# A change to a kernel

A Trainium2 kernel in Tile. Each change is traced through the code before it is run; then its result is given, and at the end why.

## The inputs

From the reference program:

~~~python
D_MODEL = 1024
BATCH = 1
SEQ = 256
DEPTH = 2
GRID_W = 64
CTX_LEN = 256
N_EVEN = (DEPTH + 1) // 2
N_ODD = DEPTH // 2
HEAD_DIM = 64
MIX_WIDTH = D_MODEL
HALF_MIX = MIX_WIDTH // 2
Q_BLOCK = 128
ROPE_THETA = 10000.0
EPS = 1e-6
N_MOD = 6
LRU_WIDTH = HALF_MIX
LRU_BLOCKS = LRU_WIDTH // HEAD_DIM
LRU_BLOCK_SIZE = LRU_WIDTH // LRU_BLOCKS
LRU_CONV = 4
LRU_C = 8.0
GQA_Q_HEADS = HALF_MIX // HEAD_DIM
GQA_KV_HEADS = 2
AB_IN = 2 * LRU_WIDTH + (GQA_Q_HEADS + 2 * GQA_KV_HEADS) * HEAD_DIM
HY_WIDTH = HALF_MIX
HY_ORDER = 2
HY_CONV = 3
HY_BANDS = 16
HY_POS_DIM = 1 + 2 * HY_BANDS
HY_FILTER_HIDDEN = 64
HY_TARGET = 1e-2
HY_FAST_PCT = 0.3
HY_SLOW_PCT = 1.5
HY_MIN_DECAY = math.log(HY_TARGET) / HY_SLOW_PCT
HY_MAX_DECAY = math.log(HY_TARGET) / HY_FAST_PCT
HY_SHIFT = 0.05
MLA_HEADS = HALF_MIX // HEAD_DIM
MLA_Q_RANK = D_MODEL // 4
MLA_KV_RANK = D_MODEL // 8
MLA_NOPE = HEAD_DIM
MLA_ROPE = HEAD_DIM // 2
MLA_V = HEAD_DIM
MLA_QK = MLA_NOPE + MLA_ROPE
D_FF = 2816
~~~

The reference program's inputs, by name, type and shape:

~~~text
x: float32 [1, 256, 1024]
c: float32 [1, 1024]
ctx: float32 [1, 256, 1024]
c_ctx: float32 [1024]
mod_w: float32 [2, 1024, 6144]
mod_b: float32 [2, 6144]
norm1_g: float32 [2, 1024]
norm2_g: float32 [2, 1024]
ab_w_in: float32 [1, 1024, 1792]
ab_w_out: float32 [1, 1024, 1024]
lru_conv_w: float32 [1, 4, 512]
lru_conv_b: float32 [1, 512]
lru_w_a: float32 [1, 2, 8, 64, 64]
lru_b_a: float32 [1, 2, 8, 64]
lru_w_x: float32 [1, 2, 8, 64, 64]
lru_b_x: float32 [1, 2, 8, 64]
lru_lambda: float32 [1, 2, 512]
gqa_q_norm: float32 [1, 64]
gqa_k_norm: float32 [1, 64]
ffn_w1: float32 [1, 1024, 2816]
ffn_w3: float32 [1, 1024, 2816]
ffn_w2: float32 [1, 2816, 1024]
cd_w_in: float32 [1, 1024, 1952]
cd_w_out: float32 [1, 1024, 1024]
hy_conv_w: float32 [1, 3, 1536]
hy_conv_b: float32 [1, 1536]
hy_filt_w1: float32 [1, 33, 64]
hy_filt_b1: float32 [1, 64]
hy_filt_w2: float32 [1, 64, 64]
hy_filt_b2: float32 [1, 64]
hy_filt_w3: float32 [1, 64, 2048]
hy_sin_freq: float32 [1, 64]
hy_skip: float32 [1, 2, 512]
mla_q_a_norm: float32 [1, 256]
mla_q_b: float32 [1, 256, 768]
mla_kv_a_norm: float32 [1, 128]
mla_kv_b: float32 [1, 128, 1024]
mla_q_norm: float32 [1, 96]
mla_k_norm: float32 [1, 96]
moe_router: float32 [1, 1024, 8]
moe_w1: float32 [1, 8, 1024, 3584]
moe_w3: float32 [1, 8, 1024, 3584]
moe_w2: float32 [1, 8, 3584, 1024]
~~~

## The kernel

This version passes the check below. Parts that the changes do not touch are left out, as marked.

~~~python
import math
from contextlib import ExitStack
import numpy as np
import concourse.bass as bass
import concourse.tile as tile
from concourse import mybir
from concourse.masks import make_identity
F32 = mybir.dt.float32
F32R = mybir.dt.float32r
I32 = mybir.dt.int32
U32 = mybir.dt.uint32
AF = mybir.ActivationFunctionType
OP = mybir.AluOpType
# ... lines 14 to 16 left out
KD = 8
S = 256
T = 512
W = 2048
DFF = 2816
NE = 8
# ... lines 23 to 46 left out
def _packs():
    where, count = {}, {}
    for n, bl in BLOCKS.items():
        for e in range(NE if n[:3] == 'moe' else 1):
# ... lines 51 to 56 left out
def host_arrays(inp):
# ... lines 58 to 63 left out
    a['par'] = np.ascontiguousarray(np.concatenate([g[n].reshape(-1, 128) for n, _ in _COLS], 0).T)
# ... lines 65 to 84 left out
    for (n, cols), m in COUNT.items():
        a[f'{n}_{cols}'] = np.empty((m * 128, cols), f)
    for (n, e, c0, w, k0, k1), ((_, cols), i) in WHERE.items():
        src = (g[n][0][e] if n[:3] == 'moe' else g[n][0])[k0 * 128:k1 * 128, c0:c0 + w]
        a[f'{n}_{cols}'][i * 128:(i + 1) * 128].reshape(128, k1 - k0, w)[:] = src.reshape(k1 - k0, 128, w).transpose(1, 0, 2)
# ... lines 90 to 97 left out
    cm, sm = angles(32)
    rope = np.concatenate([cg, sg, cm, sm], 1).astype(f)
    a['rope'] = np.ascontiguousarray(rope.reshape(2, 128, 96).transpose(1, 0, 2)).reshape(128, 192)
    t = np.arange(S, dtype=f)[:, None]
    tn = t / f(S - 1)
    bands = np.linspace(1e-4, 15, 16, dtype=f)
    ang = (f(2.0 * math.pi) * t * bands / f(S)).astype(f)
    z = np.concatenate([tn, np.cos(ang), -np.sin(ang)], -1).astype(f)
    zt = np.zeros((64, S), f)
    zt[:33] = z.T
    a['zt'] = zt
    dl = np.abs(np.linspace(math.log(1e-2) / 1.5, math.log(1e-2) / 0.3, 512, dtype=f))
    a['win'] = (np.exp(-tn * dl) + f(0.05)).astype(f)
    th = 2.0 * math.pi * (np.arange(S)[None, :] + 0.5) / 512.0 * np.arange(S)[:, None]
    c, s = np.cos(th).astype(f), np.sin(th).astype(f)
    a['dft'] = np.stack([m.reshape(2, 128, S).transpose(1, 0, 2) for m in (c, s, c.T, s.T)], 1).reshape(128, 2048).copy()
    return a
def program(tc, a, out):
    nc = tc.nc
    V, A, P, TE = nc.vector, nc.scalar, nc.gpsimd, nc.tensor
    uid = [0]
    def nm(s):
        uid[0] += 1
        return f"{s}_{uid[0]}"
    ctx = ExitStack()
    top = ctx.enter_context(tc.tile_pool(name="top", bufs=1))
    wp = ctx.enter_context(tc.tile_pool(name="wp", bufs=1))
    nw = ctx.enter_context(tc.tile_pool(name="nw", bufs=2))
    ps = ctx.enter_context(tc.tile_pool(name="ps", bufs=1, space=PSUM))
# ... lines 127 to 133 stand in the diff
        return ps.tile([128, 2, 512], F32, name=nm("p2"), tag="s2", bufs=2)
    class Halves:
        def __init__(self, tiles, rows, c):
            self.rows = -(-rows // len(tiles))
# ... lines 138 to 143 stand in the diff
            self.done = 0
        def want(self, src, n, split=True, shape=None):
            self.todo.append((src, n, split, shape))
        def pair(self, n):
            return [[wp.tile([128, W // 2], F32R, name=nm(tag), tag=tag, bufs=2 * NH) for _ in range(n)] for tag in ("whi", "wlo")]
        def load(self, r):
            src, n, split, shape = self.todo[self.pos[0]]
            src = src() if callable(src) else src
            if len(r.shape) == 3:
                nc.sync.dma_start(r, src.rearrange("p (j c) -> p j c", c=S))
            elif self.pos[0] >= len(self.todo) - TAIL[0]:
                v, w = [x.rearrange("p (j c) -> p j c", j=shape[0]) for x in (r[:, :n], src)]
                for j in range(shape[0]):
                    nc.sync.dma_start(v[:, j], w[:, j])
            else:
                nc.sync.dma_start(r[:, :n], src)
            self.raw[self.pos[0]] = r
            self.pos[0] += 1
        def load_to(self, j):
            while self.pos[0] <= min(j, len(self.todo) - 1) and self.slots is None:
                self.load(wp.tile([128, W], F32, name=nm("raw"), tag="raw", bufs=NR))
        def fill(self):
            self.lows()
            while self.slots and self.pos[0] < len(self.todo):
                make, held, until = self.slots[0]
                if until is not None and self.pos[0] > until:
                    self.slots.pop(0)
                elif held >= self.pos[1] or (held >= self.done and not self.todo[held][2]):
                    return
                else:
                    self.slots.pop(0)
                    self.slots.append([make, self.pos[0], until])
                    self.load(make())
        def split_to(self, j, lows=True):
            while self.pos[1] <= min(j, len(self.todo) - 1):
                i = self.pos[1]
                self.load_to(i)
                self.fill()
                src, n, split, shape = self.todo[i]
                r = self.raw.pop(i)
                if split:
                    hn = n // min(shape[0], 2)
                    hi, lo = self.other.pop(i, lambda: self.pair(n // hn))()
                    def part(x, a, b):
                        return x[:, a:b] if len(x.shape) == 2 else x[:, a // S:b // S, :]
                    def like(x):
                        return x if len(r.shape) == 2 else x.rearrange("p (j c) -> p j c", c=S)
                    m = TAIL[1].get(len(self.todo) - i, 1)
                    for q in [(a, b) for b in range(m) for a in range(n // hn)]:
                        a, b = q[1] * hn // m, (q[1] + 1) * hn // m
                        h, l = [like(x[q[0]][:, a:b]) for x in (hi, lo)]
                        c = part(r, q[0] * hn + a, q[0] * hn + b)
                        x = A.activation(h, c, AF.Copy)
                        if self.pin:
                            tc.keep_in_program_order(x)
                        self.rest.append((l, c, h, P if (len(self.todo) - i, q[0] + 2 * q[1]) in TAIL[2] else self.low))
                    self.parts[i] = (hi, lo)
                else:
                    self.parts[i] = r
                self.pos[1] += 1
            if lows:
                self.lows()
        def lows(self):
            for l, r, h, low in self.rest:
                x = low.tensor_tensor(l, r, h.bitcast(F32), op=OP.subtract)
                if self.pin:
                    tc.keep_in_program_order(x)
            self.rest = []
        def take(self, la=None):
            la = LA if la is None else la
            i = self.pos[2]
            self.pos[2] += 1
            self.split_to(i + la)
            self.load_to(i + la + NR)
# ... lines 218 to 223 stand in the diff
    ws = Stream()
    want, take, load_to = ws.want, ws.take, ws.load_to
    def colblk(w, c0, n, k0=0, k1=8, e=0):
        (_, cols), i = WHERE[w, e, c0, n, k0, k1]
        return a[f'{w}_{cols}'][i * 128:(i + 1) * 128, :], cols, True, (k1 - k0, n)
    want(a['dft'], W, True, (8, 256))
    FLOW0 = 't + x0 dc t kv t t t t w0 x1 g0 t g1 k e1 t q0 e0 w1 r0 s0 q1 t s1 t B0 t t g3 g2 n0 + n1 F F F G2 L L V F t L V e2 F L V e3 V G3 F r2 L F F V L L L V s2 t F o0 s3 - gl V F L V V t F o1 F L V o2 t F L L V o3 t F t V t t F L L F L V V V t L V'.split()
    seen = set()
    for x in FLOW0:
        b = {'x0': 0, 'x1': 256, 'kv': 1536, 'q0': 1024, 'q1': 1280, 'G0': 512, 'G1': 512, 'G2': 768, 'G3': 768, 'B0': 512, 'B1': 768}.get(x)
        if b is not None and b not in seen:
            seen.add(b)
            want(*colblk('ab_w_in', b, 256))
    for c0 in range(0, 1024, 256):
        want(*colblk('ab_w_out', c0, 256))
    for m0, mn in FFN_PARTS:
        for b in range(mn // 2):
            want(*colblk('ffn_w1', (m0 + 2 * b) * 128, 256))
            want(*colblk('ffn_w3', (m0 + 2 * b) * 128, 256))
        for c0 in range(0, 1024, 256):
            want(*colblk('ffn_w2', c0, 256, m0, m0 + mn))
    for k0 in (0, 4):
        want(*colblk('cd_w_in', 1536, 416, k0, k0 + 4))
    FLOW = '+ l0 t t h0 h1 l1 t h2 l2 t h3 l3 Q2 h4 U Q3 h5 K0 K1 t t t K2 h6 K3 h7 t h8 h9 P h10 t h11 t t t D c a c c a a a c c a c c a a a a c c'.split()
    seen = set()
    for x in FLOW:
        b = x if x[0] != 'h' else f'h{int(x[1:]) // 2}'
        b = b[0] if b[0] in 'QKD' else b
        if b in seen:
            continue
        seen.add(b)
        if b[0] == 'h':
            want(*colblk('cd_w_in', 256 * int(b[1:]), 256))
        elif b == 'Q':
            want(*colblk('mla_q_b', 0, 768, 0, 2))
        elif b == 'K':
            want(*colblk('mla_kv_b', 0, 1024, 0, 1))
        elif b == 'D':
# ... lines 262 to 270 stand in the diff
                for fs in ([(0, 1), (2, 3), (4, 5), (6,)] if small else [(f,) for f in range(7)])]
    moe_w = {n: a[f'{n}_{W}'].rearrange("(e b p) c -> e b p c", e=NE, p=128) for n in ('moe_w1', 'moe_w3', 'moe_w2')}
    def moe_entries(st, units, static):
        def block(n, x, b, small, shape):
            def src():
                if x in static:
                    return moe_w[n][static[x], b]
                return moe_w[n][bass.ds(which[x], 1), b].rearrange("o p c -> (o p) c")
            st.want(src, W, not small, shape)
        for n in range(len(units) + 1):
            if n < len(units):
                x, small, fs = units[n][:3]
                for w in ('moe_w1', 'moe_w3'):
                    for k in range(2):
                        for f in fs:
                            block(w, x, 2 * f + k, small, (4, 512))
            if n:
                x, small, fs = units[n - 1][:3]
                for f in fs:
                    for k in range(2):
                        block('moe_w2', x, 2 * f + k, small, (2, 1024))
    UNITS = units_of(SEQ)
    moe_entries(ws, UNITS, {0: 0})
    par = top.tile([128, NCOL], F32, name="par")
    nc.sync.dma_start(par, a['par'])
    hx = ExitStack()
    mq = hx.enter_context(tc.tile_pool(name="mq", bufs=1))
    hp = hx.enter_context(tc.tile_pool(name="hp", bufs=8))
    fp = ExitStack()
    fpool = fp.enter_context(tc.tile_pool(name="fpool", bufs=1))
# ... lines 301 to 315 left out
    P.memset(ones, 1.0)
    epsb = top.tile([128, 1], F32, name="epsb")
    P.memset(epsb, EPS)
    sc = nw.tile([128, KD, 32], F32, name="sc", tag="sc", bufs=1)
    P.memset(sc, 0.0)
    A.activation(sc[:, :, 0], col('c', 0, 8), AF.Silu)
    A.activation(sc[:, :, 1], col('c_ctx', 0, 8), AF.Silu)
    modc = top.tile([128, 2, 2, 48], F32, name="modc")
    stg = nw.tile([128, 256], F32, name="stg", tag="stg", bufs=1)
# ... lines 325 to 338 left out
    def mod_load(j):
        while mst[0] <= min(j, mst[3] - 1):
            l, g, k = mods[mst[0]]
            pool, tag, b, half = (rings[mst[0] % len(rings)] + (0,))[:4]
            if half:
                if half == 1:
                    mwide[0] = pool.tile([128, W], F32, name=nm("rm"), tag=tag, bufs=b)
                r = mwide[0][:, (half - 1) * 1024:half * 1024]
# ... lines 347 to 351 left out
    def tick(n=1, end=True):
        for _ in range(n):
# ... lines 354 to 356 left out
            if k == 0:
                mst[2] = bank("t")
            r = mraw.pop(j)
            for i in range(4):
                TE.matmul(mst[2][32 * i:32 * i + 32, :256], sc[:, k, :], r[:, i * 256:(i + 1) * 256],
# ... lines 362 to 365 left out
    def tick_end():
        l, g, k = mods[mst[1] - 1]
        A.activation(stg, mst[2][:, :256], AF.Copy)
        q = mst[2][:, 256:]
        for b in range(2):
            TE.transpose(q[:, b * 128:(b + 1) * 128], stg[:, b * 128:(b + 1) * 128], ident)
# ... lines 372 to 382 left out
        return nw.tile([128, T], F32, name=nm("sa"), tag="sa", bufs=1)
    def norm_sq(sa, k, c0=0, c1=T):
        q = sa if k == 0 else nw.tile([128, T], F32, name=nm("sq"), tag="sq", bufs=3)
        A.activation(q[:, c0:c1], xT[:, k, c0:c1], AF.Square)
        if k:
            V.tensor_tensor(sa[:, c0:c1], sa[:, c0:c1], q[:, c0:c1], op=OP.add)
# ... lines 389 to 394 left out
    def rsqrt_dve(p, n, width):
# ... lines 396 to 398 left out
        V.tensor_scalar(y.bitcast(I32), x.bitcast(I32), -0.5, float(0x5f3759df), op0=OP.mult, op1=OP.add)
        for _ in range(3):
# ... lines 401 to 407 left out
    def busy(n, w, p):
        w = w.bitcast(F32)
        for _ in range(n // 3):
# ... lines 411 to 413 left out
    def norm_sums(sa):
        pc = bank()
        TE.matmul(pc, ones, sa, start=True, stop=True)
# ... lines 417 to 438 left out
    def hilo(hi, lo, src):
        A.activation(hi, src, AF.Copy)
        V.tensor_tensor(lo, src, hi.bitcast(F32), op=OP.subtract)
    def norm_apply(pb, l, n, k, hi, lo, s):
# ... lines 443 to 447 left out
        return lambda: V.scalar_tensor_tensor(lo, z, sh, hi.bitcast(F32), op0=OP.add, op1=OP.subtract)
# ... lines 449 to 455 left out
    def mm3(p, wh, wl, xh, xl, first, last):
        TE.matmul(p, wh, xh, start=first, stop=False)
        TE.matmul(p, wh, xl, start=False, stop=False)
        TE.matmul(p, wl, xh, start=False, stop=last)
# ... lines 460 to 464 left out
    rings[:] = [(fpool, "rm", 5)] * 5 + [(mq, "rm", 2)] * 2 + [(wp, "raw", NR, h) for h in (1, 2)] + [(wp, t, 2 * NH) for t in ("whi", "wlo") for _ in range(2)]
# ... lines 466 to 468 left out
    for hf in range(4):
        nc.sync.dma_start(xT[:, 2 * hf:2 * hf + 2], a['xt'][hf * 256:hf * 256 + 256].rearrange("(j p) t -> p j t", p=128))
# ... lines 471 to 475 left out
    def sin_layer(p, bcol):
# ... lines 477 to 480 left out
        V.tensor_scalar(n, n, 12582912.0, None, op0=OP.subtract)
        c1, c2 = 6.28125, 0.0019350051879882812
        c3 = 2.0 * math.pi - c1 - c2
        for c in (c1, c2, c3):
# ... lines 485 to 488 left out
    def filt(o):
# ... lines 490 to 496 left out
        P.memset(fil[0:1, 0, 1, :], 0.0)
# ... lines 498 to 501 left out
    def spectrum(o, im, fil):
        fh = fpool.tile([128, 2, 512], F32R, name=nm("fh"), tag="fh", bufs=2)
        fl = fpool.tile([128, 2, 512], F32R, name=nm("fl"), tag="fl", bufs=2)
        fs = fpool.tile([128, 2, 512], F32, name=nm("fs"), tag="fs", bufs=1)
        if im:
            V.tensor_tensor(fs, fil[:, :, 1, :], fil[:, :, 0, :], op=OP.subtract)
        else:
            (V if o else P).tensor_tensor(fs, fil[:, :, 1, :], fil[:, :, 0, :], op=OP.add)
        A.activation(fh, fs, AF.Copy)
        V.tensor_tensor(fl, fs, fh.bitcast(F32), op=OP.subtract)
# ... lines 512 to 525 left out
    def spectra0():
        for o in range(2):
            for im in range(2):
                for _ in spectrum(o, im, fils[o]):
# ... lines 530 to 533 left out
    BEGIN = 'M a t t b t t D A N t t t t s s s t t t s s B t s s t t s t t'.split()
    if BEGIN[0] == 'M':
        begin.enter_context(tc.manual_schedule(engines={mybir.EngineType.PE}))
    for x in BEGIN[1:]:
# ... lines 538 to 545 left out
        elif x in 'ab':
            p = bank()
# ... lines 548 to 564 left out
    for _ in quarters:
# ... lines 566 to 570 left out
    def cols_fm(evac, x, blocks=(0, 1)):
        for b in blocks:
            bh, bl = take()
            pp = [bank() for _ in range(2)]
# ... lines 575 to 585 left out
        V.tensor_tensor(e, lam, x, op=OP.min)
        A.activation(e, e, AF.Exp)
        V.tensor_scalar(s2, e, 2.0, None, op0=OP.add)
        V.reciprocal(r, s2)
        V.tensor_tensor(e, e, r, op=OP.mult)
        V.tensor_tensor(s2, e, e, op=OP.mult)
# ... lines 592 to 595 left out
        V.tensor_tensor(r, r, e, op=OP.mult)
        V.tensor_scalar(x, x, 0.0, None, op0=OP.max)
        V.scalar_tensor_tensor(nsp, r, 2.0, x, op0=OP.mult, op1=OP.add)
        V.tensor_scalar(nsp, nsp, 8.0, None, op0=OP.mult)
        V.tensor_scalar(nnsp, nsp, -1.0, None, op0=OP.mult)
    xr = mp.tile([128, 4, 2, 260], F32, name="xr", tag="xg")
    P.memset(xr[:, :, :, 0:2], 0.0)
    P.memset(xr[:, :, :, 258:260], 0.0)
# ... lines 604 to 624 left out
    def head_norm(p, nh, g):
# ... lines 626 to 638 left out
        for t in range(2, 4):
# ... lines 640 to 646 left out
            V.tensor_tensor(o1, o1, tm[0], op=OP.subtract)
# ... lines 648 to 651 left out
    def k_side(p):
        A.activation(vv, p[:, :, 128:], AF.Copy)
        kn = head_norm(p, 2, 64)
        for g in range(2):
            q = bank()
# ... lines 657 to 661 left out
    def q_side(p, b):
        qn = head_norm(p, 4, 0)
        for i in range(2):
            q = bank()
            for t in range(4):
                TE.transpose(q[:, t * 128:(t + 1) * 128], qn[t][:, 2 * i:2 * i + 2, :], ident)
            for s in range(2):
# ... lines 669 to 671 left out
                V.tensor_tensor(x[lo], q[hi], x[hi].bitcast(F32), op=OP.subtract)
# ... lines 673 to 681 left out
    def gates(m):
        for ty, dst in ((0, rr), (1, ii)):
            dst[m] = lw()
            for d in range(2):
                p = bank()
# ... lines 687 to 697 left out
        V.scalar_tensor_tensor(tt[m], a2, 1.0, tt[m], op0=OP.add, op1=OP.mult)
# ... lines 699 to 701 left out
    def scans(m):
        (P if m > 1 else V).tensor_tensor(ii[m], ii[m], tt[m], op=OP.mult)
        hf, hb = tt[m][:, 0, :], tt[m][:, 1, :]
        V.tensor_tensor_scan(hf, rr[m][:, 0, :], ii[m][:, 0, :], 0.0, op0=OP.mult, op1=OP.add)
        c0 = lambda t: t[m][:, 1, S - 1::-1]
        c1 = lambda t: t[m][:, 1, T - 1:S - 1:-1]
        V.tensor_tensor_scan(c0(tt), c0(rr), c0(ii), 0.0, op0=OP.mult, op1=OP.add)
        V.tensor_tensor_scan(c1(tt), c1(rr), c1(ii), hb[:, 0:1], op0=OP.mult, op1=OP.add)
        (P if m > 1 else V).tensor_tensor(u[:, m, :], hf, hb, op=OP.add)
# ... lines 711 to 716 left out
    def lru_out(m, gate):
        hf = u[:, m, :]
        P.tensor_tensor(hf, hf, gate[:, m, :], op=OP.mult)
        y[m] = (hp.tile([128, T], F32R, name=nm("hhi"), tag="hhi"), hp.tile([128, T], F32R, name=nm("hlo"), tag="hlo"))
        A.activation(y[m][0], hf, AF.Copy)
        P.tensor_tensor(y[m][1], hf, y[m][0].bitcast(F32), op=OP.subtract)
# ... lines 723 to 729 left out
    def gate_cols(m):
# ... lines 731 to 735 left out
        p = bank("t")
# ... lines 737 to 753 left out
        V.tensor_scalar(nmx, nmx, scale, None, op0=OP.mult)
# ... lines 755 to 761 left out
    def flip(pe, nk, pool):
        pt = pool()
        for s in range(2):
            p = bank()
# ... lines 766 to 777 left out
    def attention(its, keys, scores, scale, pool, last):
# ... lines 779 to 785 left out
        def values(n):
            po[0] = last(n, its[n], pt.pop(n), po[0])
        po = [None]
        def rest():
# ... lines 790 to 798 left out
        return front, turn, values, rest
    its = [(pr, qt) for pr in range(4) for qt in range(4)]
    keys0 = lambda qt: 2 if qt < 2 else 4
    def last0(n, i, pt, po):
        pr, qt = i
        if qt == 0:
            po = bank()
# ... lines 806 to 810 left out
    front, turn, values, _ = attention(its, keys0, scores, 0.125, w4, last0)
    pq, cnt = {}, {'F': 0, 'L': 0, 'V': 0}
    for x in FLOW0:
# ... lines 814 to 827 left out
        elif x in '+-':
            ws.low = P if x == '+' else V
# ... lines 830 to 879 left out
    ws.low = V
    pn = norm_begin()
    ws.other[ws.pos[2] + 5] = lambda: [[x[:, :1024], x[:, 1024:]] for x in [wide(t).rearrange("p a b -> p (a b)") for t in ("ah", "al")]]
# ... lines 883 to 897 left out
    first = [take(0), take(0)]
    h = []
    for m0, mn in FFN_PARTS:
        act = []
        for b in range(mn // 2):
            if m0 + b == 0:
                p1, p3 = [bank(), bank()], bank2()
                h.append(norm_pair(pb, 0, 1, 0))
                for k in range(KD):
                    if k + 1 < KD:
                        h.append(norm_pair(pb, 0, 1, k + 1))
                    for (bh, bl), pq in zip(first, (p1, (p3[:, 0, :], p3[:, 1, :]))):
# ... lines 910 to 912 left out
                ws.split_to(ws.pos[2])
                order.close()
            else:
                bh, bl = take()
                p1 = [bank(), bank()]
# ... lines 918 to 923 left out
            for m in range(2):
                c = slice(m * 128, m * 128 + 128)
                s = ap.tile([128, T], F32, name=nm("fs"), tag="fs", bufs=2)
# ... lines 927 to 938 left out
        for b in range(4):
            bh, bl = take()
            for m in range(2):
                c = slice(m * 128, m * 128 + 128)
                d = 2 * b + m
                p = bank()
# ... lines 945 to 963 left out
    hl_p = ctx.enter_context(tc.tile_pool(name="hl_p", bufs=1))
# ... lines 965 to 978 left out
    pz2 = [bank2() for _ in range(2)]
    pz = [pz2[t // 2][:, t % 2, :] for t in range(4)]
    norm_mix(0)
    for k in range(KD):
# ... lines 983 to 986 left out
        if k == 3:
            ws.split_to(ws.pos[2])
# ... lines 989 to 993 left out
    ws.split_to(ws.pos[2])
# ... lines 995 to 1014 left out
    def rotate(o1, o2, x1, x2, c1, s2, s1, c2, shape):
        tm = lp.tile([128, 2, 8, 16], F32, name=nm("tm"), tag="rt", bufs=1)
        ta, tb = [tm[:, i, :shape] if shape > 1 else tm[:, i, 0] for i in range(2)]
        V.tensor_tensor(ta, x2, s2, op=OP.mult)
        V.tensor_tensor(tb, x1, s1, op=OP.mult)
        V.tensor_tensor(o1, x1, c1, op=OP.mult)
        V.tensor_tensor(o2, x2, c2, op=OP.mult)
        V.tensor_tensor(o1, o1, ta, op=OP.subtract)
        V.tensor_tensor(o2, o2, tb, op=OP.add)
    def low(t):
# ... lines 1025 to 1043 left out
        pt = bank()
# ... lines 1045 to 1051 left out
    def heads_T(x, dst, t, g):
        for hf in range(2):
            p = bank()
            for i in range(4):
                TE.transpose(p[:96, i * 128:(i + 1) * 128], x[:, 4 * hf + i, :], ident)
            o = dst[:96, 4 * hf:4 * hf + 4, t * 128:(t + 1) * 128]
# ... lines 1058 to 1100 left out
    def hy(j):
# ... lines 1102 to 1105 left out
        p = bank()
# ... lines 1107 to 1112 left out
    def tok_major(x, evac):
        for t in range(2):
            p = bank()
# ... lines 1116 to 1119 left out
    def spectra(o, fc, u):
        hs = cp.tile([128, 2, 512], F32, name=nm("hs"), tag="zc", bufs=2)
        nc.gpsimd.dma_start(hs, hsd[:, o, :, fc])
        pr, pi = bank(), bank()
# ... lines 1124 to 1130 left out
        V.tensor_tensor(t1, t1, t2, op=OP.add)
        V.tensor_tensor(t3, pi, hs[:, 0, :], op=OP.mult)
        V.tensor_tensor(t4, pr, hs[:, 1, :], op=OP.mult)
        V.tensor_tensor(t3, t3, t4, op=OP.subtract)
# ... lines 1135 to 1141 left out
    def inverse(o, fc, res, yy):
        for q, (ph, pl) in enumerate(res):
            ih, il = dft[0][:, 4 + 2 * q + fc, :], dft[1][:, 4 + 2 * q + fc, :]
            first, last = fc == 0 and q == 0, fc == 1 and q == 1
            if o == 0:
                for t in range(2):
                    c = slice(t * 128, t * 128 + 128)
                    mm3(yy[:, t, :], ih[:, c], il[:, c], ph, pl, first, last)
            else:
                for m in range(4):
                    c = slice(m * 128, m * 128 + 128)
                    d = yy[:, m // 2, (m % 2) * S:(m % 2) * S + S]
                    st = first and m % 2 == 0
                    TE.matmul(d, ph[:, c], ih, start=st, stop=False, skip_group_check=True)
                    TE.matmul(d, ph[:, c], il, start=False, stop=False, skip_group_check=True)
                    TE.matmul(d, pl[:, c], ih, start=False, stop=last, skip_group_check=True)
# ... lines 1158 to 1187 left out
    def last1(n, i, pt, po):
        pr, qt = i
        if qt == 0:
            po = bank()
# ... lines 1192 to 1199 left out
    front, _, _, rest = attention(its, lambda qt: 4, scores1, 96.0 ** -0.5, w4, last1)
    first_u, fronts, dft, bw, attn = [], 0, [], {}, rest()
    for x in FLOW:
        k, n = x[0], int(x[1:] or 0)
        if x in '+-':
            ws.low = P if x == '+' else V
# ... lines 1206 to 1211 left out
        elif k == 'D':
# ... lines 1213 to 1215 left out
            V.tensor_tensor(dft[1], draw.rearrange("p (j c) -> p j c", j=8), dft[0].bitcast(F32), op=OP.subtract)
# ... lines 1217 to 1219 left out
        elif k == 'P':
# ... lines 1221 to 1232 left out
    for _ in hyc:
        pass
    cx.close()
    ws.low = V
    er = ctx.enter_context(tc.tile_pool(name="er", bufs=1, reuse_waits="tile", side="right"))
    n0 = ws.pos[2] + 4
    def slot_wp():
        return wp.tile([128, W], F32, name=nm("raw"), tag="raw", bufs=NR)
    def slot_ep():
        return er.tile([128, W], F32, name=nm("raw"), tag="raw", bufs=NE_)
    def spare(pool, tag):
        return lambda: pool.tile([128, W], F32, name=nm("raw"), tag=tag, bufs=1)
    ws.slots = ([[spare(hl_p, "r2"), -1, None]] + [[slot_ep, -1, None] for _ in range(NE_)] + [[spare(er, "y"), -1, n0 + LY]]
                + [[slot_wp, ws.pos[0] - i, None] for i in (2, 1)])
    ws.fill()
    for _ in attn:
        pass
    l1.close()
    ep = ctx.enter_context(tc.tile_pool(name="ep", bufs=1, reuse_waits="tile"))
    mod_ring([(ep, t, 1, h) for t in ("h20", "h21", "r0", "r1") for h in (1, 2)], 96)
    h2T = ep.tile([128, KD, S], F32, name="h2T", tag="xe")
    ws.slots[0:0] = [[lambda: xT[:, :, 0:S], -1, n0 + LA_]]
    ws.fill()
    pn = norm_begin()
    for b in range(4):
        bh, bl = take(1 if b < 3 else 0)
        for m in range(2):
            d = 2 * b + m
            p = bank()
            for k in range(KD):
                c = slice(m * 128, m * 128 + 128)
                mm3(p[:, :S], bh[:, k, c], bl[:, k, c], y[k][0], y[k][1], k == 0, k == KD - 1)
            if d < KD - 1:
                resid1(1, 0, d, p[:, :S], 0)
                norm_sq(pn, d, S, T)
        if b == 2:
            ws.low = P
            ws.split_to(n0)
            ws.low = V
            warm_sqrt()
        if b == 2:
            ws.pin = True
    ws.slots[0:0] = [[spare(p, t), -1, None] for p, t in ((hl_p, "hl0"), (hl_p, "hl1"), (ep, "r0"), (ep, "r1"))]
    ws.fill()
    order = ExitStack()
    order.enter_context(tc.manual_schedule(engines=ENGINES))
    T0, T1, T2, TL, T3, T4 = 0, 2, 2, (0, 2), 1, 1
    q = nw.tile([128, T], F32, name=nm("sq"), tag="sq", bufs=3)
    resid1(1, 0, KD - 1, p[:, :S], 0)
    A.activation(q[:, S:], xT[:, KD - 1, S:], AF.Square)
    tick(T0, False)
    pc = bank2()
    for x in (pn, q):
        for t in range(2):
            TE.matmul(pc[:, 0, t:t + 1], x[:, S + t * 128:S + (t + 1) * 128], ones[:, 0:1], start=x is pn and t == 0, stop=x is q,
                      skip_group_check=True)
    rs = rsqrt(pc[:, 0, :2], 2, D)
    tick(T1, False)
    pb = pc[:, 1, :S]
    for t in range(2):
        dg = nw.tile([128, 128], F32, name=nm("dg"), tag="dg")
# ... lines 1294 to 1300 stand in the diff
    iot, tri = cst[:, :128], cst[:, 128:256]
    P.iota(iot, pattern=[[1, 128]], base=0, channel_multiplier=0, allow_small_or_imprecise_dtypes=True)
    P.memset(tri, 1.0)
    P.affine_select(tri, tri, pattern=[[1, 128]], compare_op=OP.is_gt, fill=0.0, base=0, channel_multiplier=-1)
    def h2_low(t, j):
        c = slice(j * 512, (j + 1) * 512)
        V.tensor_tensor(h2[1][:, t, c], pt[t][:, j, :], h2[0][:, t, c].bitcast(F32), op=OP.subtract)
    pl = bank()
    pt = [bank2() for _ in range(2)]
    for k in range(KD):
        z = nw.tile([128, S], F32, name=nm("xn"), tag="xn", bufs=4)
        V.tensor_tensor(z, xT[:, k, S:], pb, op=OP.mult)
        g, sh = gm[:, 1, 1, 0, k:k + 1], modc[:, 1, 0, 24 + k:25 + k]
        if k % 2:
            V.tensor_scalar(h2T[:, k, :], z, g, sh, op0=OP.mult, op1=OP.add)
        else:
            A.activation(h2T[:, k, :], z, AF.Identity, scale=g, bias=sh)
        TE.matmul(pl[:8, :S], rt[:, k, :], h2T[:, k, :], start=k == 0, stop=k == KD - 1)
        if k in TL:
            tick(1, False)
        if k == 3:
            h2 = [ep.tile([128, 2, D], F32R, name=f"h2_{i}", tag=f"h2{i}") for i in range(2)]
        if k % 4 == 3:
            if k > 4:
                lgT = nw.tile([128, S], F32, name="lgT", tag="sa", bufs=1)
                A.activation(lgT[:8, :], pl[:8, :S], AF.Copy)
            for t in range(2):
                for i in range(4):
                    TE.transpose(pt[t][:, k // 4, i * 128:(i + 1) * 128], h2T[:, k - 3 + i, t * 128:(t + 1) * 128], ident)
# ... lines 1330 to 1337 left out
    busy(B4, ww, pw)
# ... lines 1339 to 1346 left out
    tr1 = [nw.tile([128, 128], F32R, name=nm("tr1"), tag="dg") for _ in range(2)]
    for x, y in zip(tr1, (tri, ones)):
        A.activation(x, y, AF.Copy)
    V.tensor_copy(lg, pl[:, S:S + 16].rearrange("p (t e) -> p t e", t=2))
    for t in range(2):
        V.max(mx8[:, t, :], lg[:, t, :])
        V.max_index(ix8[:, t, :], mx8[:, t, :], lg[:, t, :])
    V.tensor_copy(ixf, ix8[:, :, 0:2])
    V.tensor_tensor(oh, iot[:, None, None, :8].to_broadcast([128, 2, 2, 8]), ixf[:, :, :, None].to_broadcast([128, 2, 2, 8]),
                    op=OP.is_equal)
    V.tensor_tensor(msk, oh[:, :, 0, :], oh[:, :, 1, :], op=OP.add)
    pp = bank()
    TE.matmul(pp[:, 0:8], tr1[0], msk[:, 0, :], start=True, stop=True)
    TE.matmul(pp[:, 8:16], tr1[0], msk[:, 1, :], start=True, stop=False)
    TE.matmul(pp[:, 8:16], tr1[1], msk[:, 0, :], start=False, stop=True)
    slot = ep.tile([128, 2, 8], F32, name="slot")
    V.tensor_scalar(slot, msk.bitcast(F32), -1e4, 1e4, op0=OP.mult, op1=OP.add)
    V.tensor_tensor(slot, pp[:, :16].rearrange("p (t e) -> p t e", t=2), slot, op=OP.add)
    cntf = ep.tile([128, 1], F32, name="cntf")
    cnti = ep.tile([128, 1], I32, name="cnti")
    free = [256]
    def small_tile(*shape):
        n = math.prod(shape)
        free[0] += n
        x = cst[:, free[0] - n:free[0]]
        return x.rearrange("p (a b) -> p a b", b=shape[-1]) if len(shape) == 2 else x
    key, kx8, kif, lim = [small_tile(8) for i in range(4)]
    ki8, kii = small_tile(8).bitcast(U32), small_tile(8).bitcast(I32)
    perm, io64 = small_tile(8, 8), small_tile(2, 64)
# ... lines 1376 to 1384 stand in the diff
    def gates():
        TE.matmul(pp[:, 16:24], tr1[1], msk[:, 0, :], start=True, stop=False)
        TE.matmul(pp[:, 16:24], tr1[1], msk[:, 1, :], start=False, stop=True)
        V.tensor_tensor(g2[:, :, 0:1], mx8[:, :, 1:2], mx8[:, :, 0:1], op=OP.subtract)
        A.activation(g2[:, :, 1:2], g2[:, :, 0:1], AF.Exp)
        V.tensor_scalar(g2[:, :, 2:3], g2[:, :, 1:2], 1.0, None, op0=OP.add)
        V.reciprocal(g2[:, :, 2:3], g2[:, :, 2:3])
        V.tensor_tensor(g2[:, :, 3:4], g2[:, :, 1:2], g2[:, :, 2:3], op=OP.mult)
        V.tensor_tensor(oh, oh, g2[:, :, 2:4, None].to_broadcast([128, 2, 2, 8]), op=OP.mult)
        V.tensor_tensor(gt, oh[:, :, 0, :], oh[:, :, 1, :], op=OP.add)
        off = iot[:, :8]
        V.scalar_tensor_tensor(key, pp[:, 16:24], 8.0, off, op0=OP.mult, op1=OP.add)
        V.tensor_scalar(key[:, 0:1], key[:, 0:1], 1e6, None, op0=OP.add)
        V.max(kx8, key)
        V.max_index(ki8, kx8, key)
        V.tensor_copy(kif, ki8)
        V.tensor_copy(kii, kif)
        V.tensor_tensor(perm, off[:, None, :].to_broadcast([128, 8, 8]), kif[:, :, None].to_broadcast([128, 8, 8]), op=OP.is_equal)
        for src, dst in ((slot, slots), (gt, gts)):
            V.tensor_tensor(prod, src[:, :, None, :].to_broadcast([128, 2, 8, 8]), perm[:, None].to_broadcast([128, 2, 8, 8]), op=OP.mult)
            V.tensor_reduce(dst, prod, axis=AX.X, op=OP.add)
        V.tensor_tensor(key, kx8, lim, op=OP.subtract)
        V.tensor_reduce(cntf, key, axis=AX.X, op=OP.max)
        V.tensor_scalar(cntf, cntf, 0.0, None, op0=OP.max)
        V.tensor_copy(cnti, cntf)
    def acc(t, j):
        return xT[:, 4 * t + 2 * j:4 * t + 2 * j + 2, 0:S]
    def halves(x):
        return x.rearrange("p (a b) -> p a b", a=2)
    m5 = ep.tile([128, D], F32, name="m5", tag="m5")
    def sums():
        for t in range(2):
            for j in range(2):
                p = bank()
# ... lines 1419 to 1421 left out
    def gate_cols():
        for j in range(2):
            p = bank()
# ... lines 1425 to 1429 left out
    def moe(st, units, slots, main):
        xe_q, st_q, ys = {}, {}, {}
        order_of = [u for u in units if u[3]]
        after = {u[0]: v for u, v in zip(order_of, order_of[1:])}
        end = units[-1][0]
        def pick(x, small, slots):
            sel = nw.tile([128, 2, 128], F32, name=nm("sel"), tag="xn", bufs=4)
            for t in range(2):
                V.tensor_scalar(sel[:, t, :], io64.rearrange("p a b -> p (a b)") if small else iot, slots[:, t, x:x + 1], None, op0=OP.is_equal)
            selr = nw.tile([128, 2, 128], F32R, name=nm("selr"), tag="xn", bufs=4)
            A.activation(selr, sel, AF.Copy)
            st_q[x] = sel, selr
        def gather(x, small):
            sel, selr = st_q[x]
            if small:
                xe = ep.tile([128, KD, 64], F32, name=nm("xs"), tag="xe")
                p = bank()
                for k in range(KD):
                    for i in range(2):
                        for t in range(2):
                            TE.matmul(p[:, k * 64:k * 64 + 64], h2[i][:, t, k * 128:(k + 1) * 128], selr[:, t, :64],
                                      start=i == 0 and t == 0, stop=i == 1 and t == 1)
                A.activation(xe, p.rearrange("p (k s) -> p k s", k=KD), AF.Copy)
            else:
                xe = ep.tile([128, 2, KD, 128], F32R, name=nm("xe"), tag="xe")
                xe = [xe[:, 0], xe[:, 1]]
                for i in range(2):
                    p = bank2()
                    for k in range(KD):
                        for t in range(2):
                            TE.matmul(p[:, k // 4, (k % 4) * 128:(k % 4) * 128 + 128], h2[i][:, t, k * 128:(k + 1) * 128],
                                      selr[:, t, :], start=t == 0, stop=t == 1)
                    src = p.rearrange("p b (k s) -> p (b k) s", k=4)
                    (V.tensor_copy(xe[i], src) if x == 0 and i else A.activation(xe[i], src, AF.Copy))
            sT = nw.tile([128, 2, 128], F32 if small else F32R, name=nm("sT"), tag="stg" if small else "sc", bufs=1)
            p = bank()
            for t in range(2):
                TE.transpose(p[:, t * 128:(t + 1) * 128], sel[:, t, :], ident)
            A.activation(sT, p[:, :256].rearrange("p (t s) -> p t s", t=2), AF.Copy)
            xe_q[x], st_q[x] = xe, sT
# ... lines 1470 to 1475 stand in the diff
                n = 256 * len(fs)
                for hf in range(2):
# ... lines 1478 to 1486 stand in the diff
                bh, bl = st.take()
                xh, xl = [x[:, 4 * hf:4 * hf + 4, :] for x in xe_q[x]]
                for k in range(4):
                    TE.matmul(p, xh[:, k, :], bh[:, k, :], start=hf == 0 and k == 0, stop=False)
                    TE.matmul(p, xh[:, k, :], bl[:, k, :], start=False, stop=False)
                for k in range(4):
                    TE.matmul(p, xl[:, k, :], bh[:, k, :], start=False, stop=hf == 1 and k == 3)
            return p
        def tr(s, small, n):
            p = bank("t")
            for i in range(n):
                TE.transpose(p[:, i * 128:(i + 1) * 128], s[:, i * 128:(i + 1) * 128], ident)
            if small:
                at = ep.tile([128, 4, 128], F32, name=nm("ats"), tag="ath", bufs=1)
                A.activation(at[:, :n], p[:, :n * 128].rearrange("p (i s) -> p i s", i=n), AF.Copy)
                return at
            hi, lo = [ep.tile([128, 4, 128], F32R, name=nm(t), tag=t, bufs=1) for t in ("ath", "atl")]
            hilo(hi, lo, p.rearrange("p (i s) -> p i s", i=4))
            return hi, lo
        def down(x, small, fs, at, first, last):
            for hf in range(2 * len(fs)):
                if small:
                    w = st.take(0)
# ... lines 1510 to 1517 stand in the diff
                for i in range(2):
                    for j in range(2):
                        c = slice(j * 512, (j + 1) * 512)
                        mm3(ys[x][j], at[0][:, 2 * hf + i, :], at[1][:, 2 * hf + i, :], bh[:, i, c], bl[:, i, c],
                            first and hf == 0 and i == 0, last and hf == 1 and i == 1)
        def scatter(x, small, t, j):
            p = bank()
            if small:
                h = slice(64 * j, 64 * j + 64)
                TE.matmul(p, st_q[x][h, t, :], ys[x][h], start=True, stop=True)
            else:
                yh, yl = ys[x]
                TE.matmul(p, st_q[x][:, t, :], yh[:, j, :], start=True, stop=False)
                TE.matmul(p, st_q[x][:, t, :], yl[:, j, :], start=False, stop=True)
            V.scalar_tensor_tensor(acc(t, j), halves(p), (gt if main and x == 0 else gts)[:, t, x:x + 1], acc(t, j), op0=OP.mult, op1=OP.add)
            if x == end:
                nc.scalar.dma_start(halves(out[0, t * 128:(t + 1) * 128, j * 512:(j + 1) * 512]), acc(t, j))
        def evac(x, small):
            if small:
                z = nw.tile([128, T], F32, name=nm("zt"), tag="sq", bufs=3)
                for j in range(2):
                    h = slice(64 * j, 64 * j + 64)
                    V.tensor_tensor(z[h], ys[x][h], m5[h, j * 512:(j + 1) * 512], op=OP.mult)
                ys[x] = z
                return
            y = er.tile([128, 2, 2, 512], F32R, name=nm("y"), tag="y")
            yh, yl = y[:, 0], y[:, 1]
            for j in range(2):
                m = m5[:, j * 512:(j + 1) * 512]
                z = nw.tile([128, T], F32, name=nm("zt"), tag="sa", bufs=1)
                A.activation(z, ys[x][j], AF.Copy)
                P.tensor_tensor(z, z, m, op=OP.mult)
                hilo(yh[:, j, :], yl[:, j, :], z)
            ys[x] = (yh, yl)
        x0, small0 = units[0][:2]
        if not main:
            pick(x0, small0, slots)
            gather(x0, small0)
        else:
            for t in range(2):
                A.activation(h2[0][:, t, 512:], pt[t][:, 1, :], AF.Copy)
            pick(x0, small0, slot)
# ... lines 1560 to 1562 left out
            busy(B5, ww, pw)
            gather(x0, small0)
            ws.split_to(n0 + 1)
            gates()
            tick_end()
            order.close()
            ws.pin = False
        prev = None
        due = []
        for n in range(len(units) + 1):
            if n < len(units):
                x, small, fs, first, last = units[n]
                w = 256 * len(fs) if small else 512
                p1 = up(x, small, fs)
                s = nw.tile([128, 512], F32, name=nm("es"), tag="sq", bufs=3)
                A.activation(s[:, :w], p1[:, :w], AF.Silu)
            if n:
                at = tr(prev, units[n - 1][1], 2 * len(units[n - 1][2]) if units[n - 1][1] else 4)
            for _ in range(min(2 if n and units[n - 1][1] else 1, len(due))):
                scatter(*due.pop(0))
            if n < len(units):
                p3 = up(x, small, fs)
                V.tensor_tensor(s[:, :w], s[:, :w], p3[:, :w], op=OP.mult)
                if last and x in after:
                    gather(*after[x][:2])
            if n:
                px, psmall, pfs, pfirst, plast = units[n - 1]
                if pfirst:
                    p = bank2()
                    ys[px] = p[:, 0, :] if psmall else [p[:, 0, :], p[:, 1, :]]
                down(px, psmall, pfs, at, pfirst, plast)
                if plast:
# ... lines 1595 to 1605 stand in the diff
            prev = s if n < len(units) else None
        while due:
            scatter(*due.pop(0))
# ... lines 1609 to 1622 stand in the diff
    from concourse.bass_utils import run_bass_kernel_spmd
    nc = bacc.Bacc("TRN2", target_bir_lowering=False, num_devices=1)
    arrays, aps = {}, {}
    for n, x in host_arrays(inputs).items():
        arrays[f"in_{n}_dram"] = x
        aps[n] = nc.dram_tensor(f"in_{n}_dram", x.shape, mybir.dt.from_np(x.dtype), kind="ExternalInput").ap()
    out = nc.dram_tensor("out_0_dram", (1, S, D), F32, kind="ExternalOutput").ap()
    with tile.TileContext(nc, schedule_with_timeline_sim=True) as tc:
        program(tc, aps, out)
    r = run_bass_kernel_spmd(nc, [arrays], core_ids=[0])
    return r.results[0]["out_0_dram"]
~~~

## The check

Each version is built for the chip and then run in the instruction-level simulator with its race detector on. The run must end, and the outputs must be finite and agree with the reference within bounds. A version can fail by a data race, a semaphore race, a deadlock, NaN or inf, wrong values, a read of memory that it has not written, or a refusal by the build. The simulator fills memory that was never written with NaN and refuses most reads of bytes that still belong to an earlier tile. Tile gives a tile its slot at its first write; tiles of one tag take their slots in the order in which the code first writes them, while other ready work may be reordered; a deadlock over slots is found when the kernel is built. The race detector takes semaphore waits and drains, with what follows from them, as order. Queue order serves between TensorE's matmuls and transposes, except in the row-tile case below; on another engine it does not order a compute instruction's write after an earlier compute instruction's read, whatever the distance. It also counts as data races, when nothing orders them, two engines on one PSUM bank and 32-partition quadrant, reads included; two matmuls from different row tiles of one tiling mode into one bank and quadrant; and two Pool instructions in which different Q7 cores both read or both write the same 16 partitions, the cores being counted from each operand's start partition. A wait on an engine's compute instruction covers its earlier compute instructions. Most reads of SBUF or PSUM bytes last written under another tensor's name are refused, padding included.

## Change 1, to the kernel above

~~~diff
--- before.py
+++ after.py
@@ -127,7 +127,7 @@
     TAIL = (2, {1: 2, 2: 2}, {(1, 1), (2, 1), (3, 1), (4, 1)})
     NR, NH, LA = 2, 2, 1
     B4, B5 = 7, 3
-    LY, LA_, NE_ = 37, 40, 5
+    LY, LA_, NE_ = 83, 39, 5
     def bank(tag="m"):
         return ps.tile([128, 512], F32, name=nm("pm"), tag=tag, bufs=3 if tag == "m" else 1)
     def bank2():
@@ -138,6 +138,12 @@
             self.tiles = [t[:, :self.rows * c].rearrange("p (j c) -> p j c", j=self.rows) for t in tiles]
         def __getitem__(self, i):
             return self.tiles[i[1] // self.rows][i[0], i[1] % self.rows, i[2]]
+    class Strips:
+        def __init__(self, x, shape):
+            self.x, self.n = x, shape[1] // S
+        def __getitem__(self, i):
+            c0, c1, _ = i[2].indices(self.n * S)
+            return self.x[i[0], i[1] * self.n + c0 // S:i[1] * self.n + c1 // S, :]
     class Stream:
         def __init__(self):
             self.todo, self.raw, self.parts, self.pos, self.slots, self.rest, self.pin, self.other, self.low = [], {}, {}, [0, 0, 0], None, [], False, {}, V
@@ -218,6 +224,8 @@
             self.fill()
             src, n, split, shape = self.todo[i]
             p = self.parts.pop(i)
+            if not split and len(p.shape) == 3:
+                return Strips(p, shape)
             if not split:
                 return p[:, :n].rearrange("p (j c) -> p j c", j=shape[0]) if shape else p[:, :n]
             return tuple(Halves(t, *shape) for t in p)
@@ -262,9 +270,9 @@
             want(a['dft'], W, False)
     for c0 in range(0, 1024, 256):
         want(*colblk('cd_w_out', c0, 256))
-    CAP = (128, 64)
-    BIG = 4
-    SEQ = [(0, False), (4, True), (1, False), (5, True), (2, False), (6, True), (3, False), (7, True)]
+    BIG = 2
+    CAP = [64] + [128] * BIG + [64] * (7 - BIG)
+    SEQ = [(x, CAP[x] == 64) for x in (0, 3, 1, 4, 2, 5, 6, 7)]
     which = {}
     def units_of(seq):
         return [(x, small, fs, fs[0] == 0, fs[-1] == 6) for x, small in seq
@@ -1294,7 +1302,7 @@
         V.tensor_scalar(dg, ident, rs[:, t:t + 1], None, op0=OP.mult)
         TE.matmul(pb[:, t * 128:(t + 1) * 128], ones, dg, start=True, stop=True)
     tick(T2, False)
-    pw, ww = bank(), ws.parts[n0][0][0]
+    pw, ww = bank(), ws.parts[n0]
     rt = ep.tile([128, 8, 8], F32, name="rt")
     nc.gpsimd.dma_start(rt, a['router'].rearrange("p (k e) -> p k e", k=8))
     cst = nw.tile([128, NROW], F32, name="cst", tag="row", bufs=1)
@@ -1376,9 +1384,9 @@
     prod = small_tile(128).rearrange("p (a b c) -> p a b c", a=2, b=8)
     slots, gts = [small_tile(2, 8) for i in range(2)]
     P.iota(io64, pattern=[[0, 2], [1, 64]], base=0, channel_multiplier=0, allow_small_or_imprecise_dtypes=True)
-    P.memset(lim, 8.0 * CAP[1] + 7)
-    P.memset(lim[:, :BIG], 8.0 * CAP[0] + 7)
-    P.memset(lim[:, 0:1], 8.0 * CAP[0] + 1e6)
+    P.memset(lim, 8.0 * 64 + 7)
+    P.memset(lim[:, 1:BIG + 1], 8.0 * 128 + 7)
+    P.memset(lim[:, 0:1], 8.0 * 64 + 1e6)
     def which_experts(columns):
         for x in columns:
             which[x] = nc.sync.value_load(kii[0:1, x:x + 1], min_val=0, max_val=NE - 1)
@@ -1470,6 +1478,8 @@
         def used():
             st.done = st.pos[2]
             st.fill()
+        def mm64(o, x, w, start, stop):
+            TE.matmul(o if len(w.shape) == 2 else o.rearrange("p (a b) -> p a b", b=S), x, w, start=start, stop=stop)
         def up(x, small, fs):
             p = bank()
             if small:
@@ -1478,9 +1488,9 @@
                     w = [st.take(0) for _ in fs]
                     for k in range(4):
                         for j in range(2):
-                            TE.matmul(p[64 * j:64 * j + 64, :n], xe_q[x][:, 4 * hf + k, :],
-                                      w[j][:, k, :] if len(fs) > 1 else w[0][:, k, j * 256:j * 256 + 256],
-                                      start=hf == 0 and k == 0, stop=hf == 1 and k == 3)
+                            mm64(p[64 * j:64 * j + 64, :n], xe_q[x][:, 4 * hf + k, :],
+                                 w[j][:, k, :] if len(fs) > 1 else w[0][:, k, j * 256:j * 256 + 256],
+                                 hf == 0 and k == 0, hf == 1 and k == 3)
                     used()
                 return p
             for hf in range(2):
@@ -1510,8 +1520,8 @@
                     for i in range(2):
                         half, c = (hf // 2, 2 * (hf % 2) + i) if len(fs) > 1 else (hf, i)
                         for j in range(2):
-                            TE.matmul(ys[x][64 * j:64 * j + 64], at[:, c, 64 * half:64 * half + 64], w[:, i, j * 512:(j + 1) * 512],
-                                      start=first and hf == 0 and i == 0, stop=last and hf == 2 * len(fs) - 1 and i == 1)
+                            mm64(ys[x][64 * j:64 * j + 64], at[:, c, 64 * half:64 * half + 64], w[:, i, j * 512:(j + 1) * 512],
+                                 first and hf == 0 and i == 0, last and hf == 2 * len(fs) - 1 and i == 1)
                     used()
                     continue
                 bh, bl = st.take()
@@ -1595,11 +1605,10 @@
                     evac(px, psmall)
                     due += [(px, psmall, t, j) for t in range(2) for j in range(2)]
                 if main and px == 0:
-                    if pfs[0] == 1:
+                    if pfs[0] == 0:
                         gate_cols()
-                    if pfs[0] == 2:
                         which_experts(range(1, NE))
-                    if pfs[0] == 5:
+                    if pfs[0] == 4:
                         sums()
                 if (2 if psmall else 4) in pfs and px in after:
                     pick(*after[px][:2], slots)
@@ -1609,14 +1618,15 @@
     moe(ws, UNITS, slots, True)
     most = nc.values_load(cnti[0:1, 0:1], min_val=0, max_val=8 * S)
     with tc.If(most > 0):
-        V.tensor_scalar(slots[:, :, :BIG], slots[:, :, :BIG], float(CAP[0]), None, op0=OP.subtract)
-        V.tensor_scalar(slots[:, :, BIG:], slots[:, :, BIG:], float(CAP[1]), None, op0=OP.subtract)
-        st = Stream()
-        rest = units_of([(x, False) for x in range(NE)])
-        moe_entries(st, rest, {0: 0})
-        st.slots = [[slot_wp, -1, None] for _ in range(NR)] + [[slot_ep, -1, None] for _ in range(NE_)]
-        st.fill()
-        moe(st, rest, slots, False)
+        for columns, gone in ((range(NE), CAP), ([0], [128])):
+            for x in columns:
+                V.tensor_scalar(slots[:, :, x:x + 1], slots[:, :, x:x + 1], float(gone[x]), None, op0=OP.subtract)
+            st = Stream()
+            rest = units_of([(x, False) for x in columns])
+            moe_entries(st, rest, {0: 0})
+            st.slots = [[slot_wp, -1, None] for _ in range(NR)] + [[slot_ep, -1, None] for _ in range(NE_)]
+            st.fill()
+            moe(st, rest, slots, False)
     ctx.close()
 def kernel(**inputs):
     import concourse.bacc as bacc
~~~

### Trace

1. The hunks, in order.
 - `LY, LA_` become 83 and 39: last entries allowed in the spare `er` tag "y" buffer and in `xT[:, :, 0:S]`.
 - `Strips` is new, and `take` returns it for unsplit 3-D slots.
 - `CAP` is a list of eight, `BIG` is 2, and `SEQ` is 0s, 3s, 1, 4s, 2, 5s, 6s, 7s (s = small).
 - `ww` becomes `ws.parts[n0]`.
 - `lim` gets new limits.
 - `mm64` wraps the small matmuls of `up` and `down`.
 - `gate_cols`, `which_experts` and `sums` move to units with `pfs[0]` 0, 0 and 4.
 - The `If` body runs two residual passes.

2. Entry counts. A small unit of two f has 4 `moe_w1`, 4 `moe_w3` and 4 `moe_w2` entries; the last has 2 of each. Offsets from n0: trip 0 takes 0..7, trip 1 takes 8..19, trip 2 takes 20..31, trip 3 takes 32..39, trip 4 takes 40..49. Expert 3 covers trips 4..7, and expert 1 (large) starts in trip 8 at 82. Its `evac` follows the `down` of trip 15, whose entries are 124..133.

3. `LA_`. Does `sums` write `xT[:, :, 0:S]` while weights remain there? It runs after `down` in trip 3 (`pfs[0] == 4`), so entry 39 has been read. `if until is not None and self.pos[0] > until` discards the slot from 40 on. Expert 0's first `scatter` comes after `evac` in trip 4, so the accumulator is written first. Closed.

4. `LY`. Raw entries up to 83 may sit in tag "y". The first result `y` is written after entry 133, and entry 83 was consumed in trip 8. Closed.

5. `Strips`. The DMA puts flat column f at strip f//256. For shape (4,512), n = 2, `w[j][:, k, :]` gives strips 2k..2k+2, shape [128,2,256]; `p[64*j:64*j+64, :512]` becomes [64,2,256]. The single-f form gives [128,1,256] against [64,1,256]. For (2,1024), n = 4, i = 1, j = 1 gives strips 6..8. All agree.

6. `ww`. Is it 2-D and present? `ws.split_to(n0)` stores `self.parts[i] = r`. The first `ws.fill()` offers `r2`, five `er` buffers and "y" before the `xT` slot exists, and `pos[0]` is at least n0-4, so seven loads reach n0 in a 2-D tile at the latest. The slot is not recycled: `held >= self.done and not self.todo[held][2]` holds until `used()`. The inner lines of `busy` are left out; its operand is now a 2048-wide F32 tile instead of a 1024-wide F32R one bitcast to F32.

7. `which`. Could an expert's DMA be built before its register is set? There are 14 slots (1+5+1+2+1+4). At the end of trip 1 `done` is n0+20, so loads reach about n0+34, below 40, where expert 3 starts. `which_experts` then runs. Closed.

8. Routing. Expert 0 overflows when 8·count exceeds 512; others when 8·count + off exceeds 519 or 1031. Residual reach is 64+128+128 for expert 0 and 256 for columns 1 and 2. Column 3 is the third largest of the others, at most 512/3 = 170, below 192. `gone[x]` indexes correctly in both passes. `out` is rewritten, but each later `scatter` writes `acc` after the earlier DMA read it, so the output DMAs are chained. Closed.

9. First gather. With `small0` True, `gather(x0, small0)` takes two `bank()` tiles where the large form takes two `bank2()` and one `bank()`. Tag "m" has 3 buffers: `pp` is live until `gates()`, while `pw` ends at `busy(B5, ww, pw)` and `pl` ends at the `lg` copy. Two are free. `io64` is written by `P.iota` before `pick`. Closed for PSUM.

10. The same gather's SBUF tile: `sT = nw.tile(... tag="stg" if small else "sc", bufs=1)`. Expert 0 was large, so this used "sc"; now it uses "stg". Who owns that slot? `stg = nw.tile([128, 256], F32, name="stg", tag="stg", bufs=1)`, made near the top. The code after the gather is `ws.split_to(n0 + 1)`, `gates()`, `tick_end()`, and `tick_end` does `A.activation(stg, mst[2][:, :256], AF.Copy)` followed by transposes reading `stg`. The old tile therefore has accessors later in the code than the first write of the new one.

11. Does that close a cycle? `A.activation(sT, ...)` needs the only "stg" slot, released after the transposes of `tick_end`. Those need the ScalarE write of `stg`. All lie inside `order.enter_context(tc.manual_schedule(engines=ENGINES))`, closed only after `tick_end()`. If `ENGINES` includes ScalarE, program order puts the `sT` write before the `stg` write: sT → slot → transposes → stg write → sT. The cycle holds for any input and would be found at build. Without ScalarE in the set, the `stg` write may go ahead and the cycle opens.

12. The definition of `ENGINES` is left out. The earlier region names a single engine literally as `{mybir.EngineType.PE}`, while this one uses a plural constant, and ACT and DVE work is laid out by hand inside it. Against that, `tc.keep_in_program_order(x)` on ScalarE copies would be redundant if ScalarE were already ordered. The evidence leans towards a held order without deciding it.

13. Later neighbours of one size: 0 then 3, and 5, 6, 7. `gather` for expert 3 in trip 3 wants "stg" while expert 0's `sT` is needed by scatters in trips 5 and 6. There `order` is closed; expert 3's `up` reads `xe`, not `sT`, and two "m" banks remain for the ups and scatters, so other ready work can release the slot. Tag "sq" holds s4, z0, s5 in its 3 buffers, and s6 takes s4's. This costs time but forms no cycle if slots come from a free pool.

14. Weighing. Weight indexing, spare-buffer limits, routing limits and output order close. The strongest fault is the reuse of tag "stg" by expert 0's `sT` before `tick_end` uses `stg`; under a held ScalarE order it is a build-time slot deadlock on every input. Had the order not been held, the riskiest new access would be the `xT` strips, closed by the `until` test in `fill`. The forecast is a deadlock, with real doubt from the unseen `ENGINES`.

Verdict before the run: it deadlocks (chance of passing: 42 in 100).

### Result

The version deadlocked.

~~~text
DeadlockException: Deadlock detected!
Tile sT_1130_7035 (needed by I-7039, InstActivation from kernel.py::1476) is waiting for a slot of tag 'stg' of pool 'nw' (bufs=1); all of that tag's slots are held by stg_98.
Tile raw_1159_7205 (needed by I-7206, InstDMACopy from kernel.py::165) is waiting for a slot of tag 'y' of pool 'er' (bufs=1); all of that tag's slots are held by raw_1140_7108.
Tile raw_1171_7308 (needed by I-7309, InstDMACopy from kernel.py::165) is waiting for a slot of tag 'raw' of pool 'wp' (bufs=2); all of that tag's slots are held by raw_1141_7119, raw_1143_7131.
Tile raw_1173_7320 (needed by I-7321, InstDMACopy from kernel.py::165) is waiting for a slot of tag 'r2' of pool 'hl_p' (bufs=1); all of that tag's slots are held by raw_1144_7133.
Tile pm_1148_7149 (needed by I-7150, InstMatmult from kernel.py::1508) is waiting for a slot of tag 't' of pool 'ps' (bufs=1); all of that tag's slots are held by pm_1108_6844.
Tile raw_1178_7340 (needed by I-7341, InstDMACopy from kernel.py::165) is waiting for a slot of tag 'hl0' of pool 'hl_p' (bufs=1); all of that tag's slots are held by raw_1145_7143.
Tile raw_1179_7342 (needed by I-7343, InstDMACopy from kernel.py::165) is waiting for a slot of tag 'hl1' of pool 'hl_p' (bufs=1); all of that tag's slots are held by raw_1146_7145.
Tile raw_1156_7187 (needed by I-7188, InstDMACopy from kernel.py::165) is waiting for a slot of tag 'raw' of pool 'er' (bufs=5); all of that tag's slots are held by raw_1135_7091, raw_1136_7093, raw_1139_7106, raw_1153_7177, raw_1154_7179.
If the tiles on a line above must be live at the same time, raise bufs= for their tag or give some of them another tag.
  line 1640, in kernel: with tile.TileContext(nc, schedule_with_timeline_sim=True) as tc:
~~~

## Trying a fix

Steps 10 and 11 found this fault: `sT_1130_7035` is expert 0's `sT`, and `stg_98` is the `stg` of `tick_end`. The other waits follow from the stalled order. The repair returns this `sT` to "sc" and alternates both tags, which also separates neighbours 5, 6 and 7.

~~~diff
--- before.py
+++ after.py
@@ -1470,5 +1470,5 @@
                     src = p.rearrange("p b (k s) -> p (b k) s", k=4)
                     (V.tensor_copy(xe[i], src) if x == 0 and i else A.activation(xe[i], src, AF.Copy))
-            sT = nw.tile([128, 2, 128], F32 if small else F32R, name=nm("sT"), tag="stg" if small else "sc", bufs=1)
+            sT = nw.tile([128, 2, 128], F32 if small else F32R, name=nm("sT"), tag="stg" if len(xe_q) % 2 else "sc", bufs=1)
             p = bank()
             for t in range(2):
~~~

`xe_q` is empty at the first gather, so expert 0 takes "sc", whose old tile is last read by ticks before it. Expert 3 takes "stg" after `tick_end`, and the rest alternate. Both tags already hold 1024 bytes per partition, so no space is added. The remaining risk is a fault that the deadlock hid: the strip reads, the PSUM rotation with three small experts in a row, or the two passes in the `If`. Chance of passing: 72 in 100.

The patched version passed the check.

The run confirms that the first `sT` could not wait for "stg"; the patched version was not run on a chip. Alternating the tags cures the fault and gives up no part of the change. By the code the move of expert 0 alone removes the cause found. The separation of 5, 6 and 7, and the alternation that now also reaches the large experts in the `If`, were not tested alone, so neither is shown to be needed.

## Why change 1 failed

A slot stays held until the last access to its tile in the code, and with one buffer a new tile cannot get it if that access must itself wait for the new tile's first write, here through a held order. The rule fits the message, which names the holder but not the access still to come. Before the change expert 0 was large, so its `sT` took 'sc', whose printed readers, the matmuls of `tick`, come earlier.

On a chip. The build stops while the instructions are being ordered, so no program exists and nothing reaches a chip.

The trace in hindsight. Steps 10 and 11 decided it, and both hold. Recounted and agreeing: entries 32..39, 82 and 124..133, the 14 slots, strips 6..8, and 170 below 192.

Step 12 rested on the left-out `ENGINES`. Its counter-argument from `keep_in_program_order` carried little: in this version `n0` and `n0 + 1` are unsplit, so no split copy is pinned between `ws.split_to(n0)` and `tick_end()`. The result settles that doubt in favour of a held order, likely on ScalarE. Neither wait of step 13 for 'stg' between adjacent experts arises in the patched version: 0 and 3 have different tags, and 5, 6 and 7 alternate. That run therefore does not test the step's claim that they form no cycle.

To carry over. When a flag moves a tile to another tag with one buffer, list every later access in code order to the tile already in that slot. If the last access must wait for the new tile's first write, through the order held in a `manual_schedule` region or through data, the slots deadlock.
